# A change to a kernel

A Trainium2 kernel in Tile. Each change is traced through the code before it is run; then its result is given, and at the end why.

## The inputs

From the reference program:

~~~python
D_MODEL = 2048
BATCH = 1
SEQ = 512
DEPTH = 1
CHUNK = 64
Q_BLOCK = 128
HEAD_DIM = 128
D_MIX = D_MODEL
D_SB = D_MIX // 2
D_CH = D_MIX - D_SB
N_HEADS_SB = D_SB // HEAD_DIM
N_HEADS_CH = D_CH // HEAD_DIM
LEFT_CHUNKS = 8
BAND = LEFT_CHUNKS + 1
REL_CLIP = 256
N_REL = REL_CLIP + CHUNK
D_IN = 4 * D_SB + 4 * D_CH
NORM_EPS = 1e-6
NEG_BIG = -1e30
kernel_name = "hybrid_stickbreak_chunkband_trunk"
_drawn_inputs = setup_inputs
def setup_inputs(seed: int = 0) -> dict:
    key = jax.random.key(seed)
    ks = jax.random.split(key, 8)
    x = jax.random.normal(ks[0], (BATCH, SEQ, D_MODEL), jnp.float32)
    norm_g = 1.0 + 0.02 * jax.random.normal(ks[1], (DEPTH, D_MODEL), jnp.float32)
    w_in = jax.random.normal(ks[2], (DEPTH, D_MODEL, D_IN), jnp.float32) * D_MODEL ** -0.5
    q_norm_g = 1.0 + 0.02 * jax.random.normal(ks[3], (DEPTH, HEAD_DIM), jnp.float32)
    k_norm_g = 1.0 + 0.02 * jax.random.normal(ks[4], (DEPTH, HEAD_DIM), jnp.float32)
    rel_bias = 0.1 * jax.random.normal(ks[5], (DEPTH, N_HEADS_CH, N_REL), jnp.float32)
    w_out = jax.random.normal(ks[6], (DEPTH, D_MIX, D_MODEL), jnp.float32) * D_MIX ** -0.5
    return {"x": x, "norm_g": norm_g, "w_in": w_in, "q_norm_g": q_norm_g,
            "k_norm_g": k_norm_g, "rel_bias": rel_bias, "w_out": w_out}
def setup_inputs(seed=0):
    import zlib
    import numpy as np
    out = dict(_drawn_inputs(seed))
    spreads = {}
    factors = {'norm_g': 6.422, 'q_norm_g': 8.0, 'k_norm_g': 8.0, 'rel_bias': 8.0}
    for name, (base, spread) in spreads.items():
        noise = np.random.default_rng([zlib.crc32(name.encode()), seed]).standard_normal(out[name].shape)
        drawn = base * np.exp(spread * noise) if base else spread * noise
        out[name] = __import__('jax').numpy.asarray(drawn.astype(out[name].dtype))
    for name, factor in factors.items():
        out[name] = (out[name] * factor).astype(out[name].dtype)
    return out
~~~

## The kernel

This version passes the check below. Parts that the changes do not touch are left out, as marked.

~~~python
import heapq
from contextlib import ExitStack
import concourse.bass as bass
import concourse.tile as tile
from concourse import mybir
from concourse._compat import with_exitstack
F32 = mybir.dt.float32
F32R = mybir.dt.float32r
BF16 = mybir.dt.bfloat16
AF = mybir.ActivationFunctionType
ALU = mybir.AluOpType
PSUM = bass.MemoryType.PSUM
P = 128
S = 512
D = 2048
NT = S // P
NK = D // P
HD = 128
NH = 8
NG = 8
REL_CLIP = 256
CHUNK = 64
EPS = 1e-6
NEG_BIG = -1e30
SCALE = HD ** -0.5
TABLES = "natural_log_exp_and_others"
H = 256
NP = 7
NU = 4 * NG
NR = 4
NJ = 8
WINOGRAD = (("A11", "B11", 0), ("A12", "B21", 1), ("s3", "T3", 2), ("A22", "T4", 7), ("s1", "T1", 3),
            ("s4", "B22", 6), ("s2", "T2", 4))
LAST = tuple(WINOGRAD[i] for i in (0, 1, 2, 6, 4, 5, 3))
END = tuple(WINOGRAD[i] for i in (0, 6, 2, 4, 1, 5, 3))
FIRST = tuple(WINOGRAD[i] for i in (0, 1, 6, 2, 4, 3, 5))
BOTH = (("A11", "B1", 1), ("A21", "B1", 7), ("A12", "B2", 1), ("A22", "B2", 7))
PLAIN = (("A1", "B11", 1), ("A2", "B21", 1), ("A2", "B22", 6), ("A1", "B12", 6))
ALONE = {1: 0, 6: 1, 7: 2, 5: 3}, {1: 0, 7: 1, 6: 2, 5: 3}
COVERS = dict(B1=("B11", "B12"), B2=("B21", "B22"))
TWO = {1: (1, 6), 7: (7, 5)}, {1: (1, 7), 6: (6, 5)}
TOKENS = dict(B11=0, B21=1, B22=2, T1=3, T3=4, T2=5, T4=6)
SLOT = dict(A1=0, A11=0, A21=1, s3=1, A2=4, A12=4, A22=5, s1=8, s4=9, s2=12)
PLAIN_STEPS = 8
SPARE = (5, 6, 7)
WARM = 8
@with_exitstack
def trunk_kernel(ctx: ExitStack, tc: tile.TileContext, xT, xn, wi, wqk, wo, ng, qg, kg, rel, out):
    nc = tc.nc
    cp = ctx.enter_context(tc.tile_pool(name="cp", bufs=1))
    wp = ctx.enter_context(tc.tile_pool(name="wp", bufs=1))
    ps = ctx.enter_context(tc.tile_pool(name="ps", bufs=1, space=PSUM))
    dp = ctx.enter_context(tc.tile_pool(name="dp", bufs=1, space=bass.MemoryType.DRAM))
    ctx.enter_context(tc.manual_schedule())
    act, dve, pe, sp, pool = nc.scalar, nc.vector, nc.tensor, nc.sync, nc.gpsimd
    def single(shape, name, dt=F32):
        return cp.tile(shape, dt, tag=name, name=name)
    def tmp(shape, tag, name, dt=F32, bufs=1):
        return wp.tile(shape, dt, tag=tag, name=name, bufs=bufs)
# ... lines 60 to 70 left out
    R = single([P, S], "R")
    never = single([P, P], "never")
    banks = ps.tile([P, 8, S], F32, tag="banks", name="banks")
    halves = banks.rearrange("p a (b c) -> p (a b) c", c=H)
    mixd = [dp.tile([P, S], F32, tag=f"mixd{i}", name=f"mixd{i}") for i in range(2 * NG)]
    sp.dma_start(ng_t, ng)
    clock = [0.0]
    events, ready, waiting = [], dict(PE=[], DVE=[], ACT=[], POOL=[], SP=[]), []
    busy = dict.fromkeys(ready, 0.0)
# ... lines 80 to 82 left out
    done = set()
    def later(t, fn):
        count[0] += 1
        heapq.heappush(events, (t, count[0], fn))
    class Op:
        def __init__(self, engine, cost, fn, due=None, lag=0.0, quick=False):
            self.engine, self.cost, self.fn, self.lag, self.quick = engine, cost, fn, lag, quick
            self.due = due if callable(due) else (lambda d=clock[0] + LATE if due is None else due: d)
            self.hold = False
    LATE = 5.0
    RATE, LANDING = 290e3, 2.4
    def DV(w, fn, due=None, n=1):
        return Op("DVE", (0.075 + 1.04e-3 * w) * n, fn, due)
    def AC(w, fn, due=None, n=1):
        return Op("ACT", (0.085 + 0.85e-3 * w) * n, fn, due)
    def STT(w, fn, due=None):
        return Op("DVE", 0.13 + 1.04e-3 * w, fn, due)
    def M(cost, fn):
        return Op("PE", cost, fn, 0.0)
    def G(cost, fn, due=None):
        return Op("POOL", cost, fn, due)
    def L_(nbytes, fn, due=None):
        return Op("SP", 0.47, fn, due, lag=nbytes)
    def advance(gen, rank):
        r = next(gen, None)
        if r is None:
            return
        if isinstance(r, Op):
            wait = 0.06 if r.engine != "PE" else 1.4 if position[0] < at_step[step_of[NU-4, 0]] else 0.6
            later(clock[0] + wait, lambda: ready[r.engine].append((r, gen, rank, count[0])))
        else:
            waiting.append((rank, r, gen))
    def spawn(gen, rank=(0,)):
        advance(gen, rank)
    def issue(engine, op):
        op.fn()
        busy[engine] = clock[0] + op.cost
        if op.lag:
            dma_free[0] = max(dma_free[0], clock[0] + op.cost) + op.lag / RATE
            return busy[engine] if op.quick else dma_free[0] + LANDING
        return busy[engine] + (0.17 if engine == "PE" else 0.1)
    def schedule(next_product):
        while True:
            while True:
                go_on = False
                for w in sorted(waiting, key=lambda w: w[0]):
                    if w in waiting and w[1]():
                        waiting.remove(w)
                        advance(w[2], w[0])
                        go_on = True
                if not go_on:
                    break
            for e in ready:
                if busy[e] > clock[0] + 1e-9:
                    continue
                if ready[e]:
                    k = min(ready[e], key=lambda k: (k[0].due(), k[3]))
                    if clock[0] < held[e] - 1e-9 and k[0].due() > clock[0] + 1.5:
                        continue
                    ready[e].remove(k)
                    op, gen, rank, _ = k
                    end = issue(e, op)
                    later(end, lambda gen=gen, rank=rank: advance(gen, rank))
                    later(busy[e], lambda: None)
                    if op.hold:
                        held[e] = busy[e] + 0.2
                        later(held[e], lambda: None)
                elif e == "PE":
                    op = next_product()
                    if op is not None:
                        later(issue(e, op), op.after)
                        later(busy[e], lambda: None)
            if not events:
                break
            clock[0] = events[0][0]
            while events and events[0][0] <= clock[0] + 1e-9:
                heapq.heappop(events)[2]()
    sequence = list(range(NU))
# ... lines 161 to 164 left out
    NS = len(steps_)
    def chunk(u):
        g, kind = u // 4, u % 4
        return (16 if g % 2 else 0) + kind * 4 + g // 2
    def rows(n):
        u, r = steps_[n]
        if u < NU:
            return (wi[chunk(u), h + r // 2, :, r % 2 * 2:r % 2 * 2 + 2, :] for h in (0, 2))
        q, i, h = u - NU, r // 2, r % 2
        return (wo[2 * i + k, q, :, h, :].rearrange("p (a b) -> p a b", b=H) for k in (1, 0))
    program = []
    at_step = {}
    def put(n, a, names):
        at_step.setdefault(n, len(program))
        program.extend((n, x, a) for x in names)
    def plain(u, r):
        return u < 2 or u == NU and r < PLAIN_STEPS
    def alone(u):
        return plain(u, (NR if u < NU else NJ) - 1)
# ... lines 184 to 204 left out
    def wide(x):
        return x[1] in COVERS or x[0] in ("A1", "A2")
    def filled(u, x):
        if wide(x):
            return TWO[u >= NU][x[2]]
        return (4, 5) if x[0] == "s2" and not (u == NU and PLAIN_STEPS) else (x[2],)
# ... lines 211 to 217 left out
    blocks = [1 if steps_[n][0] >= NU or len(x) > 3 else 2 for n, x, a in program]
    takes = [(0.71 if wide(x) else 0.37) * b_ for (n, x, a), b_ in zip(program, blocks)]
    begins = [0.0]
    for t_ in takes:
        begins.append(begins[-1] + t_)
    position = [0]
    def need(k, before=0.0):
        return lambda: clock[0] + begins[k] - begins[position[0]] - before
    wt_, whl = {}, {}
    def load(n, i, kk=None):
        if n not in wt_:
            wt_[n] = tmp([P, 14 * P], "wt", f"wt{n}", bufs=3)
        x = slice(0, 2) if kk is None else slice(kk, kk + 1)
        sp.dma_start(wt_[n][:, 2 * i * H:2 * (i + 1) * H].rearrange("p (a b) -> p a b", b=H)[:, x, :], list(rows(n))[i][:, x, :])
        if i and kk != 0:
            done.add(("loading", n))
    def some(x, first, *steps):
        v = x[:, first * P:(first + 1) * P]
        return bass.AP(tensor=v.tensor, offset=v.offset, ap=[v.ap[0]] + [[d * P, 2] for d in steps] + [[1, P]])
    def step_weights(n):
# ... lines 238 to 240 left out
        if n < 2:
            for kk in range(2) if n == 0 else (None,):
                for i in range(2):
                    k_ = k + 2 * i + 4 * (kk or 0)
                    yield Op("SP", 0.47, lambda: load(n, i, kk), need(k_, 8), lag=P * (2048 if kk is None else 1024), quick=True)
                    spawn(landed_half(n, k_, i, kk), (0, n, i))
            return
        def both():
            for i in range(2):
                load(n, i)
        yield Op("SP", 0.94, both, need(k, 7), lag=P * 4096)
        if plain(*steps_[n]):
            yield from split(n, 0, k)
        else:
            yield from sums(n, k, at_part[n, 1])
    def landed_half(n, k, i, kk):
        at_ = dma_free[0] + LANDING
        later(at_, lambda: None)
        yield lambda: clock[0] >= at_ - 1e-9
        yield from split(n, 0, k, i, kk)
    def sums(n, k0, k1):
        t = wt_[n]
        yield DV(512, lambda: dve.tensor_tensor(out=some(t, 8, -7, 2), in0=some(t, 5, -5, 2), in1=some(t, 1, 0, 2), op=ALU.add),
                need(k0, 4))
        spawn(split(n, 0, k0), (0, n))
        yield DV(256, lambda: dve.tensor_tensor(out=some(t, 12, 1), in0=some(t, 8, 2), in1=some(t, 0, 2), op=ALU.add), need(k1, 4))
        yield DV(256, lambda: dve.tensor_tensor(out=some(t, 9, 2), in0=some(t, 12, 1), in1=some(t, 4, 2), op=ALU.add), need(k1, 3.5))
        yield from split(n, 1, k1)
    def split(n, part, k, piece=None, kk=None):
# ... lines 270 to 277 left out
        def hi():
            if (n, part) not in whl:
                whl[n, part] = tmp([P, 2, w], f"w{part}", f"w{part}_{n}", F32R, bufs=2)
                done.add(("hi", n, part))
            act.copy(whl[n, part][:, 0, c], t)
        yield AC(c.stop - c.start, hi, need(k, 2.6))
        h, l = whl[n, part][:, 0, :], whl[n, part][:, 1, :]
        yield DV(c.stop - c.start, lambda: dve.tensor_tensor(out=l[:, c], in0=t, in1=h[:, c].bitcast(F32), op=ALU.subtract),
                 need(k, 0.5))
        for x in (2,) if part else (0, 1) if piece is None else (piece,):
            done.add(("w", n, x) if kk is None else ("w", n, x, kk))
        if part or all(("w", n, x) in done or all(("w", n, x, y) in done for y in range(2)) for x in range(2)):
            done.add(("split", n, part))
    def weights(n, name, kk=None):
# ... lines 292 to 303 left out
    X = {}
    XB, xb_tiles, staged = {}, {}, {}
    STAGE = "qk", "qk", "cq", "ck", "cv", "cg"
    HOME = "cq", "ck", "qk", "cq", "cv", "cg", "cq", "qk"
    SUMS = "qk", "qk", "qk", "qk", "qk", "ck", "qk", "ck"
    XB_HOME = ("L", "bias") + ("wth",) * 3 + ("wtl",) * 3
    def xb(j):
        tag, i = XB_HOME[j], XB_HOME[:j].count(XB_HOME[j])
        if tag not in xb_tiles:
            shape = [P, S] if j < 2 else [P, 13, P]
            xb_tiles[tag] = tmp(shape, tag, f"xb{tag}", F32R)
        t = xb_tiles[tag] if j < 2 else xb_tiles[tag].rearrange("p a b -> p (a b)")[:, i * S:(i + 1) * S]
        XB[j] = t.rearrange("p (a b) -> p a b", b=H)
        return t[:, :H], t[:, H:]
    def activations(j, mixed):
        if mixed:
            g = j // 2 * 2
            yield lambda: (("store", g, j % 2) in done and ("store", g + 1, j % 2) in done
                           and position[0] > at_step[step_of[NU - 1, j // 2]] + 6)
            yield lambda: ("scores", 2 * NG - 1) in done if HOME[j] == "qk" else emptied(HOME[j], NG - 1)
            k = at_step[step_of[NU, j]]
            kt, dt = at_step[step_of[NU + plain(NU, j), j]], 0
        else:
            k = at_step[step_of[0, j // 2]] + (len(BOTH) if j == 1 else 0)
            kt, dt = (at_step[step_of[0, 3]], 8) if j < 2 else (at_step[step_of[2, 0]], 4) if j < 4 else (at_step[step_of[2, j // 2]], 0)
        lot = ("stage", HOME[j] if mixed else j % 6)
        yield lambda: lot not in done
        done.add(lot)
        if mixed:
            if HOME[j] == "qk" and "qk" not in staged:
                staged["qk"] = tmp([P, 2, 4 * H], "qk", "xm")
            r = staged["qk"][:, 0, :] if HOME[j] == "qk" else tmp([P, 4 * H], HOME[j], f"x{j}{mixed}")
        elif STAGE[j % 6] == "qk":
            if "x" not in staged:
                staged["x"] = tmp([P, 2, 4 * H], "qk", "xq")
            r = staged["x"][:, j % 2, :]
        else:
            r = tmp([P, 4 * H], STAGE[j % 6], f"x{j}")
        X[j] = wp.tile([P, 2, 7, H], F32R, tag=f"x{j}", name=f"x{j}", bufs=1)
        h, l = X[j][:, 0], X[j][:, 1]
        f = lambda x: x.rearrange("p a b -> p (a b)")
        a, b = (mixd[NJ + j], mixd[j]) if mixed else (xT[:, j, :], xT[:, j + NJ, :])
        queue, engine = (act, "ACT") if j == 0 and not mixed else (sp, "SP")
        first = lambda: queue.dma_start(r.rearrange("p (a b) -> p a b", b=H)[:, 0:4:3, :], a.rearrange("p (a b) -> p a b", b=H))
        second = lambda: queue.dma_start(r[:, H:3 * H], b)
        one = ("B11",), f(h[:, :1]), f(l[:, :1])
        spawn(raw(j, mixed, Op(engine, 0.47, first, need(k, 10), lag=P * 2048), r, k,
                  [(0, 1) + one] + ([(3, 4, ("B12",)) + ((f(h[:, 6:]), f(l[:, 6:])) if not mixed else (None, None))] if not mixed or plain(NU, j) else []), j, not mixed, kt, dt), (0, 0, j))
        spawn(raw(j, mixed, Op(engine, 0.47, second, need(k + 2 * mixed, 9), lag=P * 2048), r, k + 2,
                  [(1, 3, ("B21", "B22"), f(h[:, 1:3]), f(l[:, 1:3]))], j + NJ, not mixed, kt, dt), (0, 0, j))
        yield lambda: all(("scaled", j, i, mixed) in done for i in (j, j + NJ))
        if mixed:
            lot_t = ("sums", "qk") if SUMS[j] == "qk" else ("stage", SUMS[j])
            yield lambda: lot_t not in done and ("scores", 2 * NG - 1) in done
            done.add(lot_t)
            if SUMS[j] == "qk" and "qk" not in staged:
                staged["qk"] = tmp([P, 2, 4 * H], "qk", "xm")
            t = staged["qk"][:, 1, :] if SUMS[j] == "qk" else tmp([P, 4 * H], SUMS[j], f"xt{j}{mixed}")
            two = lambda x: x.rearrange("p (a b) -> p a b", b=H)
            yield DV(512, lambda: dve.tensor_tensor(out=two(t[:, :2 * H]), in0=r[:, None, 3 * H:].to_broadcast([P, 2, H]),
                                                   in1=two(r)[:, 0:3:2, :], op=ALU.subtract), need(kt, dt + 4))
            yield DV(256, lambda: dve.tensor_tensor(out=t[:, 2 * H:3 * H], in0=t[:, :H], in1=r[:, 2 * H:3 * H], op=ALU.subtract), need(kt, dt + 4))
            yield DV(256, lambda: dve.tensor_tensor(out=t[:, 3 * H:], in0=t[:, 2 * H:3 * H], in1=r[:, H:2 * H], op=ALU.add), need(kt, dt + 4))
        else:
            tag = ("v", "wth", "wtl")[j % 3]
            yield lambda: ("sums", tag) not in done
            done.add(("sums", tag))
            shape = [P, 2, S] if tag == "v" else [P, 13, P]
            t = tmp(shape, tag, f"xt{j}").rearrange("p a b -> p (a b)")[:, :4 * H]
            q = lambda x, i: x[:, i * H:(i + 1) * H]
            g1, g2 = ng_t[:, j:j + 1], ng_t[:, j + NJ:j + NJ + 1]
            for o, i, g_, b_, op in ((0, 0, g1, q(r, 3), ALU.subtract), (1, 2, g2, q(r, 3), ALU.subtract),
                                     (2, 2, g2, q(t, 0), ALU.subtract), (3, 1, g2, q(t, 2), ALU.add)):
                yield STT(256, lambda: dve.scalar_tensor_tensor(out=q(t, o), in0=q(r, i), scalar=g_, in1=b_, op0=ALU.mult, op1=op,
                                                              reverse1=op == ALU.subtract), need(kt, dt + 4))
        spawn(released(j, lot, mixed), (0, 0, j))
        if not mixed:
            yield lambda: position[0] >= at_step[step_of[1, j // 2]] + len(BOTH)
        yield AC(1024, lambda: act.copy(f(h[:, 3:]), t), need(kt, dt + 2.6))
        yield DV(1024, lambda: dve.tensor_tensor(out=f(l[:, 3:]), in0=t, in1=f(h[:, 3:]).bitcast(F32), op=ALU.subtract), need(kt, dt + 0.5))
        done.update(("x", j, x, mixed) for x in ("T1", "T2", "T3", "T4"))
        done.remove(lot_t if mixed else ("sums", tag))
        names = ("B11", "B21") + (("B12",) if not mixed or plain(NU, j) else ())
        yield lambda: all(("x", j, x, mixed) in done for x in names)
        done.add(("staged", j, mixed))
    def released(j, lot, mixed):
        names = ("B11", "B21") + (("B12",) if not mixed or plain(NU, j) else ())
        yield lambda: all(("x", j, x, mixed) in done for x in names)
        done.remove(lot)
        done.add(("released", j, mixed))
    START = at_step[1]
    def raw(j, mixed, load_, r, k, parts, channels, scaled, kt, dt):
        yield load_
        g_ = ng_t[:, channels:channels + 1] if scaled else None
        for x in parts:
            spawn(raw_split(j, mixed, r, k + 3 if mixed and x[2] == ("B12",) else k, g_, *x), (0, 0, j))
        if scaled and parts[-1][2] == ("B12",):
            yield lambda: ("x", j, "B12", 0) in done and position[0] >= START
            s_ = r[:, 3 * H:]
            yield AC(H, lambda: act.activation(s_, s_, AF.Copy, scale=g_), need(kt, 6 + dt))
        done.add(("scaled", j, channels, mixed))
    def raw_split(j, mixed, r, k, gain, x0, x1, names, h, l):
        if h is None:
            last = 2 * NG - 1
            yield lambda: (("prep", last, 1), ("soft", last), ("values", last))[min(j, 2)] in done
            h, l = xb(j)
        s_ = r[:, x0 * H:x1 * H]
        if gain is None:
            yield AC((x1 - x0) * H, lambda: act.copy(h, s_), need(k, 2.6))
            yield DV((x1 - x0) * H, lambda: dve.tensor_tensor(out=l, in0=s_, in1=h.bitcast(F32), op=ALU.subtract), need(k, 0.5))
        else:
            if j == 0 and x0 == 3:
                yield DV(H, lambda: dve.tensor_scalar(out=h, in0=s_, scalar1=gain, scalar2=None, op0=ALU.mult), need(k, 2.6))
            else:
                yield AC((x1 - x0) * H, lambda: act.activation(h, s_, AF.Copy, scale=gain), need(k, 2.6))
            yield STT((x1 - x0) * H, lambda: dve.scalar_tensor_tensor(out=l, in0=s_, scalar=gain, in1=h.bitcast(F32), op0=ALU.mult,
                                                                    op1=ALU.subtract), need(k, 0.5))
        done.update(("x", j, x, mixed) for x in names)
    def three(o, lh, ll, rh, rl, start, stop, early=False, **kw):
        pe.matmul(o, lh, rh, start=start, stop=False, **kw)
        for x, y in ((ll, rh), (lh, rl)) if early else ((lh, rl), (ll, rh)):
            pe.matmul(o, x, y, start=False, stop=stop and (x is ll) != early, **kw)
    def unit_banks(u, a):
        if alone(u):
            return ((0, 1), (2, 3))[u] if u < NU else ((4, 0), (1, 3))[a]
        if a:
            return 3, 5, 6, 7
        b = 4 * (sequence.index(u) - 1) if u < NU else 4
        return [(b + i) % 5 for i in range(4)]
    def place(u, a, half):
        b = unit_banks(u, a)
        half = ALONE[u >= NU][half] if alone(u) else half
        return b[half // 2] * 2 + half % 2
# ... lines 437 to 479 left out
    def next_product():
# ... lines 481 to 500 left out
        two = len(filled(u, program[k][1])) > 1
        op = Op("PE", (0.69 if wide(program[k][1]) else 0.347 if two else 0.36) * blocks[k], lambda: product(k))
        def after():
            for y in filled(u, program[k][1]):
                if last_half[u, a, y] == k:
                    done.add(("product", u, y, a))
            if last_half[u, a, half] == k:
                if (u, a) not in combining:
                    combining.add((u, a))
                    spawn((copied if alone(u) else ending if u == NU + 3 and a else combine)(u, a), (0, 0))
        op.after = after
        return op
    def result(u, a):
        if u >= NU:
            tag = (("wth", "wtl"), ("cv", "cg"))[u % 2][a]
            yield lambda: ("co", tag) not in done and all(("released", j, 1) in done for j in range(NJ) if HOME[j] == tag)
            done.add(("co", tag))
            t = tmp([P, 2, S], tag, f"co{u}_{a}")
            return [t.rearrange("p h (b f c) -> p h b f c", f=2, c=P)[:, :, :, f, :] for f in range(2)], t
        tag = ("cq", "ck", "cv", "cg")[u % 4]
        yield lambda: emptied(tag, u // 4 - 1)
        C[u // 4, u % 4] = t = tmp([P, 2, S], tag, f"c{u}")
        v = t.rearrange("p a (b c) -> p a b c", c=H)
        return [v[:, 0], v[:, 1]], t
    def view(u):
        if u < NU:
            return lambda x: x
        return lambda x: x.rearrange("p (b c) -> p b c", c=P) if len(x.shape) == 2 else x.rearrange("p a (b c) -> p a b c", c=P)
    def pair(u, a, x, y):
        i, j = place(u, a, x), place(u, a, y)
        return halves[:, i:j + 1:j - i, :]
    def copied(u, a):
        there = lambda *x: lambda: all(("product", u, y, a) in done for y in x)
        c, t = yield from result(u, a)
        for f, (x, y) in enumerate(((1, 6), (7, 5)) if u < NU else ((1, 7), (6, 5))):
            yield there(x, y)
            yield AC(512, lambda: act.copy(c[f] if u < NU else t[:, f, :], pair(u, a, x, y) if u < NU else banks[:, place(u, a, x) // 2, :]), clock[0] + 1)
            for z in (x, y):
                del holder[place(u, a, z)]
        yield from finish(u, a, t)
    def finish(u, a, t):
        if u < NU:
            done.add(("unit", u))
            return
        rows_ = lambda h: slice((2 * h + a) * P, (2 * h + a + 1) * P)
        qs = slice((u - NU) * S, (u - NU + 1) * S)
        for h in range(2):
            spawn(residual(u, a, t, h, rows_(h), qs), (0, 0))
        yield lambda: all(("stored", u, a, h) in done for h in range(2))
        done.remove(("co", (("wth", "wtl"), ("cv", "cg"))[u % 2][a]))
    def combine(u, a):
        there = lambda *x: lambda: all(("product", u, y, a) in done for y in x)
        def soon(d, half=None):
            t = clock[0] + d
            k = None if half is None else next_use.get((u, a, place(u, a, half) // 2))
            if k is None:
                return t
            wanted = need(k, 1.0)
            return lambda: min(t, wanted())
        one = lambda x: halves[:, place(u, a, x), :]
        v = view(u)
        tag = "bias" if a else "U"
        def free(*names):
            for x in names:
                del holder[place(u, a, x)]
        def urgent(op):
            op.hold = u >= NU
            return op
        yield there(0, 1)
        yield lambda: ("U", tag) not in done
        done.add(("U", tag))
        x = []
        def first():
            x.append(tmp([P, S], tag, "U").rearrange("p (a b) -> p a b", b=H))
            act.copy(x[0], pair(u, a, 0, 1))
        yield AC(512, first, soon(1, 0))
        w = [v(x[0][:, i, :]) for i in range(2)]
        free(0, 1)
        yield there(4)
        c, t = yield from result(u, a)
        yield urgent(DV(256, lambda: dve.tensor_tensor(out=c[0][:, 1], in0=v(one(4)), in1=w[0], op=ALU.add), soon(1, 4)))
        free(4)
        if not (u == NU and PLAIN_STEPS):
            yield urgent(DV(256, lambda: dve.tensor_tensor(out=c[0][:, 1], in0=v(one(5)), in1=c[0][:, 1], op=ALU.add), soon(1, 5)))
            free(5)
        final = u == NU + 3
        xf = [xres[a].rearrange("p h (b f c) -> p h b f c", f=2, c=P)[:, :, :, f, :] for f in range(2)] if final else None
        if u < NU:
            spawn(block(u, c[0][:, 0], w), (0, 0))
        else:
            yield urgent(DV(256, lambda: dve.tensor_tensor(out=c[0][:, 0], in0=w[0], in1=w[1], op=ALU.add), soon(1)))
        yield there(2, 3)
        yield lambda: u >= NU or ("block", u) in done
        sub_ = lambda o, i, j: dve.tensor_tensor(out=o, in0=i, in1=j, op=ALU.subtract)
        add_ = lambda o, i, j: dve.tensor_tensor(out=o, in0=i, in1=j, op=ALU.add)
        yield urgent(DV(512, lambda: sub_(v(x[0]), v(pair(u, a, 2, 3)), c[0][:, 1][:, None].to_broadcast(list(v(x[0]).shape))), soon(1, 2)))
        free(2)
        yield urgent(DV(256, lambda: add_(c[1][:, 1], v(one(3)), w[0]), soon(1, 3)))
        free(3)
        if u == NU and PLAIN_STEPS:
            yield there(5)
            yield urgent(DV(256, lambda: add_(c[1][:, 1], c[1][:, 1], v(one(5))), soon(1)))
            free(5)
        if final:
            where = lambda h: out[(2 * h + a) * P:(2 * h + a + 1) * P, (u - NU) * S:(u - NU + 1) * S]
            def both_x():
                sub_(w[1], w[1], xf[0][:, 1])
                add_(w[0], w[0], xf[1][:, 0])
            yield urgent(DV(256, both_x, soon(0.5), n=2))
            for f in range(2):
                spawn(aside(c[f][:, f], xf[f][:, f], f), (0, 0))
        yield there(6)
        yield urgent(DV(256, lambda: sub_(c[0][:, 1], v(one(6)), w[1]), soon(0.5, 6)))
        free(6)
        if final:
            spawn(stored(lambda: sp.dma_start(where(1), t[:, 1, :]), 1), (0, 0))
        yield there(7)
        yield urgent(DV(256, lambda: add_(c[1][:, 0], v(one(7)), w[0]), soon(0.2, 7)))
        free(7)
        done.remove(("U", tag))
        if final:
            yield from stored(lambda: sp.dma_start(where(0), t[:, 0, :]), 0)
        else:
            yield from finish(u, a, t)
    def ending(u, a):
        there = lambda *x: lambda: all(("product", u, y, a) in done for y in x)
        one = lambda x: halves[:, place(u, a, x), :]
        v = view(u)
        def free(*names):
            for x in names:
                del holder[place(u, a, x)]
        def add(o, x, y, op=ALU.add):
            return DV(256, lambda: dve.tensor_tensor(out=o, in0=x, in1=y, op=op), 0.0)
        yield there(0)
        x = []
        def first():
            x.append(tmp([P, S], "bias", "U").rearrange("p (a b) -> p a b", b=H))
            act.copy(x[0][:, 0], one(0))
        yield AC(256, first, 0.0)
        p1, u4 = v(x[0][:, 0]), v(x[0][:, 1])
        free(0)
        c, t = yield from result(u, a)
        xf = xres[a].rearrange("p h (b f c) -> p h b f c", f=2, c=P)
        xf = [xf[:, :, :, f, :] for f in range(2)]
        spawn(apart(c[0][:, 0], p1, xf[0][:, 0], "c11"), (0, 0))
        yield there(4, 5)
        u2, u3 = c[0][:, 1], c[1][:, 0]
        yield add(u2, v(one(4)), p1)
        yield add(u2, v(one(5)), u2)
        free(4, 5)
        yield there(2)
        yield add(u3, v(one(2)), u2, ALU.subtract)
        free(2)
        yield add(c[1][:, 1], u3, xf[1][:, 1])
        spawn(apart(u3, u3, xf[1][:, 0], "c21"), (0, 0))
        yield there(3)
        yield add(c[1][:, 1], v(one(3)), c[1][:, 1])
        yield add(u4, v(one(3)), u2, ALU.subtract)
        free(3)
        yield add(c[0][:, 1], xf[0][:, 1], u4, ALU.subtract)
        spawn(first_block(u, c[0][:, 0], x[0][:, 0], one(1), v, there, free), (0, 0))
        where = lambda h: out[(2 * h + a) * P:(2 * h + a + 1) * P, (u - NU) * S:(u - NU + 1) * S]
        yield there(6)
        yield add(c[0][:, 1], v(one(6)), c[0][:, 1])
        free(6)
        spawn(aboard(lambda: act.dma_start(where(1), t[:, 1, :])), (0, 0))
        yield there(7)
        yield lambda: "c21" in done
        yield add(c[1][:, 0], v(one(7)), c[1][:, 0])
        free(7)
        yield lambda: "c11 all" in done
        yield from stored(lambda: sp.dma_start(where(0), t[:, 0, :]))
    def block(u, c, w):
        yield G(0.8, lambda: pool.tensor_tensor(out=c, in0=w[0], in1=w[1], op=ALU.add), clock[0])
        done.add(("block", u))
    def first_block(u, c, x, p, v, there, free):
        yield there(1)
        yield lambda: "c11" in done
        yield AC(256, lambda: act.copy(x, p), 0.0)
        free(1)
        yield G(0.75, lambda: pool.tensor_tensor(out=c, in0=c, in1=v(x), op=ALU.add), clock[0])
        done.add("c11 all")
    def aboard(fn):
        yield Op("ACT", 0.47, fn, 0.0, lag=P * 2048)
    def apart(c, p, x, name):
        yield G(0.75, lambda: pool.tensor_tensor(out=c, in0=p, in1=x, op=ALU.add), clock[0])
        done.add(name)
    def aside(c, x, f):
        yield G(0.75, lambda: pool.tensor_tensor(out=c, in0=c, in1=x, op=ALU.add), clock[0])
        done.add(("aside", f))
    def stored(fn, f=None):
        yield lambda: f is None or ("aside", f) in done
        yield L_(P * 2048, fn, clock[0])
    def residual(u, a, co, h, rows_, qs):
        op = G(1.2, lambda: pool.dma_start(co[:, h, :], xn_rows(rows_)[:, qs], accum_op=ALU.add))
        yield op
        later_ = clock[0] + 5.0
        later(later_, lambda: None)
        yield lambda: clock[0] >= later_ - 1e-9
        yield L_(P * 2048, lambda: sp.dma_start(out[rows_, qs], co[:, h, :]))
        done.add(("stored", u, a, h))
    def xn_rows(rows_):
        return xn[rows_.start // P]
    xres = {}
    def residual_load(a):
        tag = ("v", "qk")[a]
        yield lambda: position[0] >= at_step[step_of[NU + 1, 1]]
        def fn():
            xres[a] = t = tmp([P, 2, S], tag, f"xres{a}")
            for h in range(2):
                sp.dma_start(t[:, h, :], xn[2 * h + a][:, 3 * S:])
        yield Op("SP", 0.94, fn, None, lag=P * 4096)
        done.add(("xres", a))
    def emptied(tag, g):
        n = head(g, 1)
        k = ("cq", "ck", "cv", "cg").index(tag)
        if g < 0:
            return ("released", k + 2, 0) in done
        if k == 0 and g % 2 and ("read", n, 2) not in done:
            return False
        return (("read", n, 0), ("read", n, 1), ("c_v", g), ("store", g, 1))[k] in done
    def rsqrt(v, y, n):
        w = nwt[:, :n]
        yield lambda: "nwt" not in done
        done.add("nwt")
        yield AC(n, lambda: act.activation(w, v, AF.Ln))
        yield AC(n, lambda: act.activation(y, w, AF.Exp, scale=-0.5))
        def newton():
            dve.tensor_tensor(out=w, in0=y, in1=y, op=ALU.mult)
            dve.tensor_tensor(out=w, in0=w, in1=v, op=ALU.mult)
            dve.tensor_scalar(out=w, in0=w, scalar1=-0.5, scalar2=1.5, op0=ALU.mult, op1=ALU.add)
            dve.tensor_tensor(out=y, in0=y, in1=w, op=ALU.mult)
        yield DV(4, newton, n=5)
        done.remove("nwt")
    def x_stats():
        yield lambda: position[0] > 18
        for t in range(NT):
            for i in range(4):
                k, = yield from buffer("W")
                spawn(x_stat(t, i, k), (0, 1))
                yield lambda: ("stat", t, i, "load") in done
    def x_stat(t, i, k):
        x = []
        def fn():
            x.append(tmp([P, S], "W", "xs", bufs=3))
            sp.dma_start(x[0], xn[t][:, i * S:(i + 1) * S])
            done.add(("stat", t, i, "load"))
        yield L_(P * 2048, fn, 45.0 + 0.1 * (4 * t + i))
        x_, = x
        yield AC(512, lambda: act.activation(x_, x_, AF.Square, accum_out=ssx[:, t * 4 + i:t * 4 + i + 1]), 75.0)
        drop("W", k)
        done.add(("stat", t, i))
    def x_rstd():
        yield lambda: all(("stat", t, i) in done for t in range(NT) for i in range(4))
        def fn():
            dve.tensor_reduce(out=vx, in_=ssx.rearrange("p (a b) -> p a b", b=4), axis=mybir.AxisListType.X, op=ALU.add)
            dve.tensor_scalar(out=vx, in0=vx, scalar1=1.0 / D, scalar2=EPS, op0=ALU.mult, op1=ALU.add)
        yield DV(16, fn, 0.0, n=2)
        yield from rsqrt(vx, rstd, NT)
        yield DV(4, lambda: dve.tensor_tensor(out=rstd2, in0=rstd, in1=rstd, op=ALU.mult), 0.0)
        yield DV(4, lambda: dve.tensor_scalar(out=rstds, in0=rstd, scalar1=SCALE, scalar2=None, op0=ALU.mult), 0.0)
        ks = yield from buffer("W", 2)
        o = tmp([P, P], "W", "ones", F32R, bufs=3)
        d = tmp([P, S], "W", "diag", bufs=3)
        yield G(0.3, lambda: pool.memset(o.bitcast(F32), 1.0))
        for t in range(NT):
            yield DV(128, lambda: dve.tensor_scalar(out=d[:, t * P:(t + 1) * P], in0=ident, scalar1=rstd[:, t:t + 1], scalar2=None,
                                                   op0=ALU.mult), 0.0)
        k, = yield from buffer("L")
        h, l = tmp([P, S], "bias", "dh", F32R), tmp([P, S], "L", "dl", F32R)
        yield AC(512, lambda: act.copy(h, d), 0.0)
        yield DV(512, lambda: dve.tensor_tensor(out=l, in0=d, in1=h.bitcast(F32), op=ALU.subtract), 0.0)
        i = yield from take("R")
        def spread():
            pe.matmul(banks[:, i, :], o, h, start=True, stop=False)
            pe.matmul(banks[:, i, :], o, l, start=False, stop=True)
# ... lines 777 to 783 left out
    C = {}
# ... lines 785 to 787 left out
    def take(who):
        yield lambda: len(owner) < len(SPARE)
        i = next(i for i in SPARE if i not in owner)
        owner[i] = who
        return i
    def give(i):
        del owner[i]
    def buffer(tag, n=1):
        ring, most = live[tag], dict(L=1, W=3)[tag]
        yield lambda: not any(ring[i] for i in range(len(ring) + n - most) if i >= 0)
        ring += [True] * n
        return [len(ring) - n + i for i in range(n)]
    def drop(tag, i):
        live[tag][i] = False
    def head(g, h):
        return 2 * g + h
    def qk_of(g, h):
        n = head(g, h)
        yield lambda: ("scores", n - 1) in done if n else ("unit", 1) in done and all(("released", j, 0) in done for j in (0, 1, 6, 7))
        if n not in qk:
            qk[n] = tmp([P, 4, S], "qk", f"qk{n}", F32R)
        return qk[n]
    def prep_a(g, kind, h):
        yield lambda: "R" in done and ("unit", 4 * g + kind) in done
        f = C[g, kind][:, h, :]
        if kind:
            yield DV(512, lambda: dve.tensor_tensor(out=f, in0=f, in1=R, op=ALU.mult))
        t = yield from qk_of(g, h)
        yield AC(512, lambda: act.copy(t[:, 2 * kind, :], f))
        yield DV(512, lambda: dve.tensor_tensor(out=t[:, 2 * kind + 1, :], in0=f, in1=t[:, 2 * kind, :].bitcast(F32), op=ALU.subtract))
        done.add(("read", head(g, h), kind))
        done.add(("prep", head(g, h), kind))
    def scores(z, n, b):
        m = P * (b + 1)
        t = qk[n]
        s_ = slice(b * P, (b + 1) * P)
        if b == 0:
            pe.matmul(z[:, :2 * P].rearrange("p (a b) -> p a b", a=2), t[:, 0, s_], t[:, 2:, :m], start=True, stop=False, skip_group_check=True)
            pe.matmul(z[:, :m], t[:, 1, s_], t[:, 2, :m], start=False, stop=True, skip_group_check=True)
            return
        three(z[:, :m], t[:, 0, s_], t[:, 1, s_], t[:, 2, :m], t[:, 3, :m], True, True)
    def score(g, h):
        n = head(g, h)
        yield lambda: all(("prep", n, k) in done for k in range(2)) and (n == 0 or ("scores", n - 1) in done)
        for b in range(NT):
            i = None
# ... lines 834 to 840 left out
            L = tmp([P, S], "L", "L")[:, :w] if g % 2 == 0 else None
            W = tmp([P, S], "W", "W", bufs=3)[:, :w]
# ... lines 843 to 847 left out
    def joined(n, b, z_, z, *rest):
        both = banks[:, z_, :2 * P].rearrange("p (a b) -> p b a", a=2)
        z = banks[:, z_, 2 * P:3 * P]
        yield DV(2 * P, lambda: dve.tensor_reduce(out=z, in_=both, axis=mybir.AxisListType.X, op=ALU.add))
        yield from (score_a if len(rest) > 3 else score_b)(n, b, z_, z, *rest)
    def score_a(n, b, z_, z, L, W, w, i, k):
        d = slice(w - P, w)
        q_ = rstds[:, b:b + 1]
        yield DV(P, lambda: dve.tensor_tensor(out=z[:, d], in0=z[:, d], in1=never, op=ALU.add))
        yield AC(w, lambda: act.activation(L, z, AF.Abs, scale=q_))
        yield AC(w, lambda: act.activation(L, L, AF.Exp, scale=-1.0))
        yield AC(w, lambda: act.activation(L, L, AF.Ln, bias=1.0))
        yield AC(w, lambda: act.activation(W, z, AF.Relu, scale=q_))
        yield Op("DVE", 0.08 + 2.1e-3 * w, lambda: dve.tensor_tensor_scan(
            out=W[:, ::-1], data0=L[:, ::-1], data1=W[:, ::-1], initial=0.0, op0=ALU.add, op1=ALU.add))
        drop("L", i)
        yield STT(w, lambda: dve.scalar_tensor_tensor(out=W, in0=z, scalar=q_, in1=W, op0=ALU.mult, op1=ALU.subtract))
        give(z_)
        yield AC(w, lambda: act.activation(W, W, AF.Exp))
        spawn(turn(n, b, W, k), (n, 2))
    ssq = single([P, 2, 2, NT], "ssq")
# ... lines 869 to 872 left out
    def prep_b(g, kind, h):
        n = head(g, h)
        yield lambda: "R" in done and ("unit", 4 * g + kind) in done
        yield lambda: all(("read", n - 1, k) in done for k in range(2)) if h else kind == 0 or ("read", n, 0) in done
        yield lambda: not h or kind == 0 or ("read", n, 0) in done
        k, = yield from buffer("L")
# ... lines 879 to 882 left out
        def turn_(src):
            for t in range(NT):
                pe.transpose(b[:, t * P:(t + 1) * P], src[:, t * P:(t + 1) * P], ident)
        yield M(0.5, lambda: turn_(f))
        def squares():
            for t in range(NT):
                act.activation(t_[:, t * P:(t + 1) * P], b[:, t * P:(t + 1) * P], AF.Square,
                               accum_out=ssq[:, kind, h, t:t + 1])
        yield Op("ACT", 2.0, squares)
        if kind == 0:
            give(i)
        done.add(("read", n, kind))
        v, y = vq[:, kind, h, :], rq[:, kind, h, :]
        def norms():
            dve.tensor_tensor(out=v, in0=ssq[:, kind, h, :], in1=rstd2, op=ALU.mult)
            dve.tensor_scalar(out=v, in0=v, scalar1=1.0 / HD, scalar2=EPS, op0=ALU.mult, op1=ALU.add)
        yield DV(4, norms, n=3)
        yield from rsqrt(v, y, NT)
        yield DV(4, lambda: dve.tensor_tensor(out=y, in0=y, in1=rstd, op=ALU.mult))
        if kind == 0:
            drop("L", k)
            def both():
                dve.tensor_scalar(out=yn[:, h, :], in0=y, scalar1=-1.0, scalar2=None, op0=ALU.mult)
                dve.reciprocal(out=yi[:, h, :], in_=y)
            yield DV(4, both, n=2)
            done.add(("factor", n))
            return
        def scaled():
            for t in range(NT):
                act.activation(t_[:, t * P:(t + 1) * P], b[:, t * P:(t + 1) * P], AF.Copy, scale=y[:, t:t + 1])
        yield Op("ACT", 1.5, scaled)
        d = yield from qk_of(g, h)
        yield M(0.5, lambda: turn_(t_))
# ... lines 916 to 918 left out
    def heads(n, kind, d, x, scale):
        yield AC(512, lambda: act.activation(d[:, 2 * kind, :], x, AF.Copy, scale=scale))
        yield STT(512, lambda: dve.scalar_tensor_tensor(out=d[:, 2 * kind + 1, :], in0=x, scalar=scale, in1=d[:, 2 * kind, :].bitcast(F32),
                                                       op0=ALU.mult, op1=ALU.subtract))
        done.add(("prep", n, kind))
    def prep_q(g, h):
        n = head(g, h)
        yield lambda: "R" in done and ("unit", 4 * g) in done
        d = yield from qk_of(g, h)
        yield from heads(n, 0, d, C[g, 0][:, h, :], qgs)
        done.add(("read", n, 2))
    def load_bias(g, h):
        n = head(g, h)
        before = n - 1 if h else n - 3
        yield lambda: ("unit", 4 * g) in done and (before < 0 or ("soft", before) in done)
        b = tmp([P, S], "bias", "bias")
        row = rel[g // 2 * 2 + h]
        yield L_(P * 2048, lambda: sp.dma_start(b, bass.AP(tensor=row.tensor, offset=row.offset, ap=[[1, P], [1, S]])))
        yield G(0.4, lambda: pool.memset(b[0:CHUNK, 0:CHUNK], NEG_BIG))
        bias[n] = b
    def score_b(n, b, z_, z, p_, w, k):
        st = tmp([P, 2], "st", "st", bufs=4)
        h = n % 2
        yield lambda: ("factor", n) in done
        yield AC(w, lambda: act.activation(p_, bias[n][:, :w][:, ::-1], AF.Copy, scale=yi[:, h, b:b + 1]))
        yield DV(w, lambda: dve.tensor_tensor_reduce(out=p_, in0=z, in1=p_, scale=-1.0, scalar=3e38,
                                                    op0=ALU.add, op1=ALU.min, accum_out=st[:, 0:1]))
        give(z_)
        if b == NT - 1:
            done.add(("soft", n))
        yield DV(1, lambda: dve.tensor_tensor(out=st[:, 0:1], in0=st[:, 0:1], in1=rq[:, 0, h, b:b + 1], op=ALU.mult))
        yield AC(w, lambda: act.activation(p_, p_, AF.Exp, bias=st[:, 0:1], scale=yn[:, h, b:b + 1], accum_out=st[:, 1:2]))
        yield DV(1, lambda: dve.reciprocal(out=st[:, 1:2], in_=st[:, 1:2]))
        yield AC(w, lambda: act.activation(p_, p_, AF.Copy, scale=st[:, 1:2]))
        spawn(turn(n, b, p_, k), (n, 2))
    def turn(n, b, src, k):
        yield lambda: ("turn", n, b - 1) in done if b else ("values", n - 1) in done if n else all(("staged", j, 0) in done for j in range(NJ))
        i = yield from take(("turn", n, b))
        if b == 0:
# ... lines 958 to 960 left out
        def fn():
            for j in range(b + 1):
                pe.transpose(t[:, j * P:(j + 1) * P], src[:, j * P:(j + 1) * P], ident)
# ... lines 964 to 968 left out
        blocks = slice(b, b + 3 * b + 1, 3)
        yield AC(w, lambda: act.copy(th[:, blocks, :], tv))
        yield DV(w, lambda: dve.tensor_tensor(out=tl[:, blocks, :], in0=tv, in1=th[:, blocks, :].bitcast(F32), op=ALU.subtract))
        give(i)
        done.add(("turned", n, b))
    def v_turn(g, h):
        n = head(g, h)
        yield lambda: "R" in done and ("unit", 4 * g + 2) in done
        yield lambda: ("values", n - 1) in done if n else all(("staged", j, 0) in done for j in range(NJ))
        i = yield from take(("v", g, h))
        f = C[g, 2][:, h, :]
        b = banks[:, i, :]
        def fn():
            for t in range(NT):
                pe.transpose(b[:, t * P:(t + 1) * P], f[:, t * P:(t + 1) * P], ident)
        yield M(0.5, fn)
        def scaled():
            for t in range(NT):
                act.activation(f[:, t * P:(t + 1) * P], b[:, t * P:(t + 1) * P], AF.Copy, scale=rstd[:, t:t + 1])
        yield Op("ACT", 1.25, scaled)
        give(i)
        d = vv[n] = tmp([P, 2, S], "v", "v", F32R)
        yield AC(512, lambda: act.copy(d[:, 0, :], f))
        yield DV(512, lambda: dve.tensor_tensor(out=d[:, 1, :], in0=f, in1=d[:, 0, :].bitcast(F32), op=ALU.subtract))
        done.add(("v read", n))
        done.add(("v", g, h))
    def values(g, h):
        n = head(g, h)
        yield lambda: ("v", g, h) in done and all(("turned", n, b) in done for b in range(NT))
        i = yield from take(("values", n))
        y = banks[:, i, :]
        def fn():
            d = vv.pop(n)
            th, tl = wT.pop(n)
            for j in range(NT):
                a = 4 * j
                m = NT - j
                f = lambda x: x[:, a:a + m, :].rearrange("p a c -> p (a c)")
                js = slice(j * HD, (j + 1) * HD)
                three(y[:, j * P:], d[:, 0, js], d[:, 1, js], f(th), f(tl), j == 0, j == NT - 1)
# ... lines 1009 to 1011 left out
        if moved:
            yield lambda: ("v read", head(g, 1)) in done
            y = C[g, 2][:, h, :]
            yield AC(512, lambda: act.copy(y, banks[:, i, :]))
            give(i)
        yield lambda: ("gates", g) in done
        f = C[g, 3][:, h, :]
        yield DV(512, lambda: dve.tensor_tensor(out=f, in0=y, in1=f, op=ALU.mult))
        if not moved:
            give(i)
        done.add(("mix", g, h))
        if h:
            done.add(("c_v", g))
        yield L_(P * 2048, lambda: sp.dma_start(mixd[(1 - g % 2) * NJ + g // 2 * 2 + h], f))
        done.add(("store", g, h))
    def gates(g):
        yield lambda: "R" in done and ("unit", 4 * g + 3) in done
        f = C[g, 3]
        yield DV(1024, lambda: dve.tensor_tensor(out=f, in0=f, in1=R[:, None, :].to_broadcast([P, 2, S]), op=ALU.mult))
        def silu():
            act.activation(f, f, AF.Silu)
            act.preload_act_table_set(TABLES)
        yield Op("ACT", 3.7, silu)
        done.add(("gates", g))
    zz = single([P, S], "zz", F32R)
    dve.memset(zz.bitcast(F32), 0.0)
    for i in range(WARM):
        pe.matmul(banks[:, 7, :], zz[:, :P], zz, start=True, stop=True)
    pool.memset(ident, 0.0)
    pool.affine_select(out=ident, in_=ident, compare_op=ALU.not_equal, fill=1.0, base=0,
                       pattern=[[-1, P]], channel_multiplier=1)
    pool.memset(never, 0.0)
    pool.affine_select(out=never, in_=never, compare_op=ALU.is_gt, fill=NEG_BIG, base=0,
                       pattern=[[-1, P]], channel_multiplier=1)
    def constants():
        yield Op("ACT", 1.28, lambda: act.preload_act_table_set(TABLES), -5.0)
        yield lambda: position[0] > 20
        def gains():
            sp.dma_start(qg_t, qg)
            sp.dma_start(kg_t, kg)
        yield Op("SP", 0.94, gains, 25.0)
        yield lambda: position[0] > 60
        yield DV(1, lambda: dve.tensor_scalar(out=qgs, in0=qg_t, scalar1=SCALE, scalar2=None, op0=ALU.mult), 40.0)
    for j in range(NJ):
        spawn(activations(j, 0), (0, 0, j))
# ... lines 1057 to 1080 left out
def kernel(x, norm_g, w_in, q_norm_g, k_norm_g, rel_bias, w_out):
# ... lines 1082 to 1084 left out
    def a(v):
        return np.asarray(v)
# ... lines 1087 to 1103 left out
    aps = {n: nc.dram_tensor(f"in_{n}", v.shape, mybir.dt.from_np(v.dtype), kind="ExternalInput").ap()
           for n, v in ins.items()}
    o = nc.dram_tensor("out", (S, D), F32, kind="ExternalOutput").ap()
# ... lines 1107 to 1111 left out
~~~

## The check

Each version is built for the chip and then run in the instruction-level simulator with its race detector on. The run must end, and the outputs must be finite and agree with the reference within bounds. A version can fail by a data race, a semaphore race, a deadlock, NaN or inf, wrong values, a read of memory that it has not written, or a refusal by the build. The simulator fills memory that was never written with NaN and refuses most reads of bytes that still belong to an earlier tile. Tile gives a tile its slot at its first write; tiles of one tag take their slots in the order in which the code first writes them, while other ready work may be reordered; a deadlock over slots is found when the kernel is built.

## Change 1, to the kernel above

~~~diff
--- before.py
+++ after.py
@@ -374,8 +374,8 @@
             g1, g2 = ng_t[:, j:j + 1], ng_t[:, j + NJ:j + NJ + 1]
             for o, i, g_, b_, op in ((0, 0, g1, q(r, 3), ALU.subtract), (1, 2, g2, q(r, 3), ALU.subtract),
                                      (2, 2, g2, q(t, 0), ALU.subtract), (3, 1, g2, q(t, 2), ALU.add)):
-                yield STT(256, lambda: dve.scalar_tensor_tensor(out=q(t, o), in0=q(r, i), scalar=g_, in1=b_, op0=ALU.mult, op1=op,
-                                                              reverse1=op == ALU.subtract), need(kt, dt + 4))
+                yield G(1.0, lambda: pool.scalar_tensor_tensor(out=q(t, o), in0=q(r, i), scalar=g_, in1=b_, op0=ALU.mult, op1=op,
+                                                               reverse1=op == ALU.subtract), need(kt, dt + 4))
         spawn(released(j, lot, mixed), (0, 0, j))
         if not mixed:
             yield lambda: position[0] >= at_step[step_of[1, j // 2]] + len(BOTH)
~~~

### Trace

1. One hunk, in the non-mixed branch of `activations`. The four `scalar_tensor_tensor` calls move from `dve` to `pool`, and the host-side op changes from `STT(256, ...)` to `G(1.0, ...)`. Operands are unchanged: `q(t, o)`, `q(r, i)`, `g_` from `ng_t`, `b_`. Tags touched: "v", "wth", "wtl" for `t`, and "qk", "cq", "ck", "cv", "cg" for `r`. No PSUM bank or explicit semaphore is touched. The modelled cost goes from 0.13 + 1.04e-3·256 = 0.396 to 1.0, and the ready list from DVE to POOL.

2. Memory of the operands. Does GpSimd meet PSUM? `t = tmp(shape, tag, f"xt{j}")` and `r = tmp([P, 4 * H], ...)` or `staged["x"][:, j % 2, :]` come from `wp`, which has no `space=`, so they are SBUF. The creation of `ng_t` is in lines left out; it is filled by `sp.dma_start(ng_t, ng)` and serves as an activation scale. The Trainium skill, "PSUM — Partial Sum Buffer", says DMA cannot reach PSUM, so `ng_t` is not there. `tmp` defaults to `dt=F32`, so no output is F32R.

3. The instruction on this engine. It has two tensor inputs, a per-partition scalar, `op0=ALU.mult`, `op1` add or subtract, and `reverse1`. The Trainium skill, "VectorE: DVE Perf Modes", names `scalar_tensor_tensor` where it lists the instructions whose SBUF input start partitions the back end compares; all inputs here start at partition 0. The Trainium skill does not say whether GpSimd has this instruction. The printed code uses `pool` only for `tensor_tensor`, `memset`, `affine_select` and `dma_start`. This question stays open.

4. Data flow for one j, with H = 256. Trip 0 writes t[0:256] from r[0:256] and r[768:1024]. Trip 1 writes t[256:512] from r[512:768] and r[768:1024]. Trip 2 writes t[512:768] from r[512:768] and t[0:256]. Trip 3 writes t[768:1024] from r[256:512] and t[512:768]. The lambda binds late, but the generator is suspended at `yield` until `issue` has called `op.fn()`, so each call sees its own trip. The arithmetic is the same fp32 expression.

5. Pool after Pool. Trips 2 and 3 read what earlier Pool instructions wrote. The Trainium skill, "GPSIMD Engine Reference", warns that a Pool instruction may read stale bytes from partitions a different core wrote. These reads are elementwise over the same 128 partitions, so each core rereads its own 16. The dependency also goes through tile `t`, which Tile tracks.

6. Cross-engine edges. `r[:, 3 * H:]` is scaled in place by `act.activation(s_, s_, AF.Copy, scale=g_)` in `raw`, and the sums are traced only after `("scaled", j, i, mixed) in done`. That is an ACT write then a Pool read on one tile, in trace order. The readers `act.copy(f(h[:, 3:]), t)` and the DVE subtract follow in the same generator, so all four writes precede them.

7. Slot reuse. `spawn(released(j, lot, mixed), ...)` comes after the four-trip loop, so `lot` leaves `done` only after every Pool read of `r` is traced. For j = 0 and j = 6, both `j % 2 = 0` of `staged["x"]`, lot ("stage", 0) holds the j = 6 load back. For `t`, j = 0, 3, 6 share "v", j = 1, 4, 7 share "wth", j = 2, 5 share "wtl"; `done.remove(... ("sums", tag))` follows the last reader. `turn` and `v_turn` for n = 0 wait on `("staged", j, 0)` for all j before reusing those tags.

8. Shifted timing. The 32 ops now cost 32.0 on POOL instead of 12.7 on DVE, so the host schedule reorders. Is any early tag guarded by time alone? In `combine`, `tmp([P, S], tag, "U")` is guarded by `("U", tag)`. `emptied(tag, -1)` returns `("released", k + 2, 0) in done`, and `copied` for units 0 and 1 now waits longer on j = 2 and 3. Those sums need `("sums", "wtl")` and `("sums", "v")`; the latter frees after `position[0] >= at_step[step_of[1, 0]] + len(BOTH)`, a progress condition unchanged by cost. `x_rstd` writes `tmp([P, S], "bias", "dh", F32R)` without a printed flag, behind stats gated by `position[0] > 18`. `next_product` and `product` are partly left out, so their gating is not traced.

9. Pool neighbours. The `ident` and `never` setup is traced at the start. `block` appears only from unit 2 on and touches `c` and `w`. Every Pool wait points to an earlier traced instruction, so no cycle forms in the printed lines.

10. Weighing. No printed line yields a race, a stale read or wrong values. Two risks remain possible: a build refusal of `pool.scalar_tensor_tensor` with `reverse1` (step 3), met first if it exists, and a slot order disturbed by the new timing (step 8). The riskiest new access is the Pool read of `q(r, 3)`, closed by `yield lambda: all(("scaled", j, i, mixed) in done ...)`. The version is expected to pass, with the refusal as the main alternative.

Verdict before the run: it passes the check (chance of passing: 52 in 100).

### Result

The version was refused by the build.

~~~text
ValueError: I-219: Engine Pool is invalid for TensorScalarPtr instruction. Must be DVE. A scalar_tensor_tensor runs only on the Vector engine (DVE), and the compiler refuses the program. Use nc.vector.scalar_tensor_tensor
  line 1079, in trunk_kernel: schedule(next_product)
  line 144, in schedule: end = issue(e, op)
  line 118, in issue: op.fn()
  line 377, in <lambda>: yield G(1.0, lambda: pool.scalar_tensor_tensor(out=q(t, o), in0=q(r, i), scalar=g_, in1=b_, op0=ALU.mult, op1=op,
~~~

## Trying a fix

The build rejects the engine: a `scalar_tensor_tensor`, which the message names as a TensorScalarPtr instruction, runs only on DVE. Step 3 left this question open. Line 377 is the `G(1.0, ...)` line of the change, reached through `op.fn()` in `issue` when the first of the four sums was traced; the change from `dve` to `pool` set it off. With `reverse1` the first three trips compute `b_ - q(r, i) * g_`, and the last computes `b_ + q(r, i) * g_`. A repair that keeps all the arithmetic on Pool has to supply the same product and sum in instructions that Pool accepts. `pool.tensor_tensor` is already used in `block`, `apart` and `aside`. Two of them, with the gain broadcast over H columns, keep all the arithmetic on Pool. No other printed `pool` call is a `scalar_tensor_tensor`.

~~~diff
--- before.py
+++ after.py
@@ -375,6 +375,8 @@
             for o, i, g_, b_, op in ((0, 0, g1, q(r, 3), ALU.subtract), (1, 2, g2, q(r, 3), ALU.subtract),
                                      (2, 2, g2, q(t, 0), ALU.subtract), (3, 1, g2, q(t, 2), ALU.add)):
-                yield G(1.0, lambda: pool.scalar_tensor_tensor(out=q(t, o), in0=q(r, i), scalar=g_, in1=b_, op0=ALU.mult, op1=op,
-                                                               reverse1=op == ALU.subtract), need(kt, dt + 4))
+                def scaled_sum():
+                    pool.tensor_tensor(out=q(t, o), in0=q(r, i), in1=g_.to_broadcast([P, H]), op=ALU.mult)
+                    pool.tensor_tensor(out=q(t, o), in0=b_, in1=q(t, o), op=op)
+                yield G(1.0, scaled_sum, need(kt, dt + 4))
         spawn(released(j, lot, mixed), (0, 0, j))
         if not mixed:
~~~

Both instructions are the kind that `block` issues on Pool, and `b_` as the first input gives the reversed subtraction. `q(t, o)` never overlaps `b_`, so the product can wait there. Each core rereads only its own partitions. The new risks are the broadcast of a one-column slice, which resembles the printed broadcasts over a dimension of size one, and a slot fault in the new host order that the refusal hid. Both look smaller than the fault removed. Chance of passing: 83 in 100.

The patched version passed the check.

The run confirms that Pool accepts the two `tensor_tensor` calls with the broadcast gain, and that the outputs stay within bounds; the patched version was not run on a chip. The patch removes the refused instruction and keeps the sums on Pool. It gives up the fused instruction: the 32 calls become 64 Pool calls, while `G(1.0, ...)` keeps the modelled cost of one. Leaving the product on `dve` and the sum on `pool` is another place to split, not tried.

## Why change 1 failed

The deciding rule comes from the message: Pool has no `scalar_tensor_tensor`, whatever the operands and `reverse1` are. Before the change, the same operands were legal because the call went to `dve`, as do the calls in `raw_split`, `score_a` and `heads`. The first such call issued on Pool stopped the build, before any dependency, slot or value was judged.

On a chip. The build refuses this version, so no program exists and nothing reaches a chip.

The trace in hindsight. Step 3 asked the deciding question and stopped at "This question stays open." Step 10 then forecast a pass, "with the refusal as the main alternative", assuming without support that GpSimd has the instruction. The printed code pointed to refusal: every printed `scalar_tensor_tensor` of the passing kernel is on `dve`, and the helper `STT` is fixed to "DVE". The refusal needs no particular schedule, so the closures of steps 4 to 9 could not outweigh it. Step 10's "with `reverse1`" is not what the message objects to.

Step 3's list of `pool` uses holds for the printed lines, and it named the instruction from which the patched version is built. The figures 0.396, 12.7 and 32.0 of steps 1 and 8 recount correctly. The failing version never reached the orderings of steps 5 to 9. The patched version did pass the check with these sums on Pool, but with two instructions per trip, so it bears on those steps only indirectly.

To carry over. When a change moves an instruction to another engine, settle first whether that engine has the instruction, and rank an unanswered doubt above every ordering check. `scalar_tensor_tensor` runs only on the Vector engine, and the build refuses it on GpSimd; a product followed by a sum or a subtraction, as here, can stay there as two `tensor_tensor` calls.
